# A change to a kernel

A Trainium2 kernel in raw Bass. Each change is traced through the code before it is run; then its result is given, and at the end why.

## The inputs

From the reference program:

~~~python
D_MODEL = 1024
BATCH = 1
SEQ = 256
DEPTH = 1
DEC_BATCH = 8
DEC_SEQ = 1
PAST_LEN = 2048
PAGE_SIZE = 128
N_BRANCH = 4
BR_WIDTH = D_MODEL // 2
N_GROUPS = 4
GROUP_CH = BR_WIDTH // N_GROUPS
CHUNK = 128
CONV_B_WIDTH = 3
POOL_WINDOWS = (2, 4, 8, 16)
POOL_STATE = max(POOL_WINDOWS) - 1
CONF_WIDTH = 31
N_EXPERTS = 64
TOP_K = 8
N_EXPERT_GROUPS = 8
TOPK_GROUPS = 4
D_EXPERT = D_MODEL // 4
D_SHARED = D_EXPERT
ROUTED_SCALE = 2.5
EPS = 1e-6
A_COLS = 2 * BR_WIDTH
B_COLS = 3 * BR_WIDTH
C_COLS = BR_WIDTH
D_COLS = 2 * BR_WIDTH
G_COLS = N_BRANCH * D_MODEL
IN_COLS = A_COLS + B_COLS + C_COLS + D_COLS + G_COLS
IN_SPLITS = (A_COLS, A_COLS + B_COLS, A_COLS + B_COLS + C_COLS, A_COLS + B_COLS + C_COLS + D_COLS)
kernel_name = "hybrid_gated_conv_pool_chunkmlp_moe_decoder_step"
~~~

The reference program's inputs, by name, type and shape:

~~~text
x_prompt: float32 [1, 256, 1024]
x_sample: float32 [8, 1, 1024]
state_conv: float32 [1, 8, 2, 512]
state_pool: float32 [1, 8, 15, 512]
state_conf: float32 [1, 8, 30, 512]
c_prompt: float32 [1, 1024]
c_sample: float32 [8, 1024]
ada_w: float32 [1, 1024, 6144]
ada_b: float32 [1, 6144]
norm1_g: float32 [1, 1024]
norm2_g: float32 [1, 1024]
w_in: float32 [1, 1024, 8192]
sgu_ln_g: float32 [1, 512]
sgu_ln_b: float32 [1, 512]
sgu_w: float32 [1, 4, 128, 128]
sgu_b: float32 [1, 4, 128]
conv_w: float32 [1, 3, 512]
pool_w: float32 [1, 4, 128, 128]
pool_scale: float32 [1, 512]
conf_w: float32 [1, 31, 512]
conf_b: float32 [1, 512]
conf_ln_g: float32 [1, 512]
conf_ln_b: float32 [1, 512]
w_branch: float32 [1, 4, 512, 1024]
w_out: float32 [1, 1024, 1024]
router_w: float32 [1, 1024, 64]
router_bias: float32 [1, 64]
e_gate: float32 [1, 64, 1024, 256]
e_up: float32 [1, 64, 1024, 256]
e_down: float32 [1, 64, 256, 1024]
s_gate: float32 [1, 1024, 256]
s_up: float32 [1, 1024, 256]
s_down: float32 [1, 256, 1024]
final_g: float32 [1024]
~~~

## The kernel

This version passes the check below. Parts that the changes do not touch are left out, as marked.

~~~python
from contextlib import ExitStack
import numpy as np
import concourse.bass as bass
from concourse import mybir
F32 = mybir.dt.float32
F32R = mybir.dt.float32r
I32 = mybir.dt.int32
ALU = mybir.AluOpType
ACT = mybir.ActivationFunctionType
AX = mybir.AxisListType
P = 128
D = 1024
KT = D // P
BR = D // 2
CT = BR // P
SEQ = 256
NS = 8
TOK = SEQ + NS
TILES = [(0, P), (P, P), (2 * P, NS)]
NC_ROWS = NS + 1
HC, HP, HF = 2, 15, 30
NE = 64
NG = 8
TOPG = 4
FE = D // 4
EPS = 1e-6
ROUTED_SCALE = 2.5
BLK = 512
UNIT = BLK // 2
RING = 4
NBANK = 8
R_CONFW, R_CONVW, R_CONFB, R_CLNG, R_CLNB, R_PSC, R_N1G = 0, 31, 34, 35, 36, 37, 38
NPROW = 40
BLOCKS = ([("ada", j) for j in range(4)]
# ... lines 35 to 38 left out
UNITS = [(kind, j, h) for kind, j in BLOCKS for h in range(2)]
UNIT_AT = {u: i for i, u in enumerate(UNITS)}
SPLIT = [u for u in UNITS if u[0] != "ada"]
SPLIT_AT = {u: i for i, u in enumerate(SPLIT)}
BR_ORDER = (2, 1, 0, 3)
MIX_ORDER = (2, 0, 1)
LIST_BANK = 7
def jobs_of_mixer():
    out = ["cT", "prow0", "wsT"]
    out += [("hist", n) for n in range(4)]
    for kind, j in BLOCKS:
# ... lines 50 to 85 left out
JOBS = jobs_of_mixer()
JOB = {name: i for i, name in enumerate(JOBS)}
FIRST_BANK = (LIST_BANK - JOB["lists"]) % NBANK
def bank_of(name):
    return (JOB[name] + FIRST_BANK) % NBANK, JOB[name] // NBANK
LAST_JOB = {}
for _kind, _j, _h in UNITS:
    if _kind == "ada":
        LAST_JOB[_kind, _j, _h] = ("ada", _j, _h)
    elif _kind == "br":
        LAST_JOB[_kind, _j, _h] = ("pr", _j, 4 * _h + 3)
    elif _kind == "out":
        LAST_JOB[_kind, _j, _h] = ("mix", MIX_ORDER[-1], _j)
    elif _j == 1:
        LAST_JOB[_kind, _j, _h] = ("v", _h, 2)
    elif _j < 8:
        LAST_JOB[_kind, _j, _h] = ("z", _j, 2 * _h + 1)
    else:
        LAST_JOB[_kind, _j, _h] = ("zg", (_j - 8) // 2, 4 * (_j % 2) + 2 * _h + 1)
BIG = 4096.0
CAP = P
ROUNDS = -(-TOK // CAP)
UNROLL = 4
NPARAM = 8
SLOTF = 2 * KT * FE + 2 * D
def bass_decoder_step(nc, x_prompt, x_sample, state_conv, state_pool, state_conf, c_prompt, c_sample,
# ... lines 112 to 117 left out
    with ExitStack() as ctx:
        def sb(name, shape, dt=F32):
            return ctx.enter_context(nc.sbuf_tensor(name, shape, dt))
        twins = {}
        def sb_twin(name, shape):
            t = sb(name, shape)
            at = nc.sbuf_base - 4 * int(np.prod(shape[1:]))
            twins[name] = nc.alloc_sbuf_tensor_at(name + "_r", shape, F32R, offset=at)
            return t
        def as_r(ap):
            return bass.AP(tensor=twins[ap.tensor.name], offset=ap.offset, ap=ap.ap)
        def sem(name):
            return ctx.enter_context(nc.semaphore(name))
        psum = ctx.enter_context(nc.psum_tensor("psum", [P, NBANK, 512], F32))
        wexp = sb_twin("wexp", [P, UNROLL, SLOTF])
        ring_room = wexp[:, 2:4, :].rearrange("p a n -> p (a n)").rearrange("p (s n) -> p s n", s=RING + 2)
        early = wexp[:, 0:2, :].rearrange("p a n -> p (a n)")
        used = [0]
        def take(n):
            at = used[0]
            used[0] += n
            assert used[0] <= 2 * SLOTF
            return early[:, at:at + n]
# ... lines 141 to 144 left out
        AT_GLUP = used[0]
        gluP = take(CT * (HF + TOK)).rearrange("p (c t) -> p c t", c=CT)
        zcP = take(CT * (HP + TOK)).rearrange("p (c t) -> p c t", c=CT)
        AT_CGP = used[0]
# ... lines 149 to 154 left out
        hT = sb_twin("hT", [P, KT, TOK])
        mod = sb("mod", [NC_ROWS, 4 * D])
        bc = sb("bc", [P, 4, D])
        mT = sb_twin("mT", [P, KT, TOK])
# ... lines 159 to 220 left out
        hT_hi = xnf[:, 784:784 + KT * TOK].rearrange("p (k t) -> p k t", k=KT)
        y_hi = early[:, AT_CGP:AT_CGP + CT * TOK].rearrange("p (c t) -> p c t", c=CT)
        m_hi = sg
        spare_hi = [early[:, AT_GLUP:AT_GLUP + KT * UNIT], early[:, AT_YBR1:AT_YBR1 + KT * UNIT]]
# ... lines 225 to 245 left out
        S = {n: sem(n) for n in names}
# ... lines 247 to 251 left out
        def col(c, r, n=P):
            return prm[0:n, c, r:r + 1]
        def await_full(eng, name):
            b, before = bank_of(name)
            eng.wait_ge(bank_full[b], before + 1)
            return psum[:, b, :]
        def free(ins, name):
            return ins.then_inc(bank_free[bank_of(name)[0]], 1)
        def await_freed(eng, name):
            b, before = bank_of(name)
            eng.wait_ge(bank_free[b], before + 1)
        def need(eng, sem_, value):
            if not isinstance(value, int) or value > 0:
                eng.wait_ge(sem_, value)
        def unit_source(kind, j, h):
            if kind == "br":
                return w_branch[0, j, :, h * BLK:(h + 1) * BLK].rearrange("(k p) n -> p k n", p=P)
            w = {"ada": ada_w, "win": w_in, "out": w_out}[kind]
            at = j * BLK + h * UNIT
            return w[0, :, at:at + UNIT].rearrange("(k p) n -> p k n", p=P)
        def unit_view(u):
            return ring_room[:, UNIT_AT[u] % RING, :].rearrange("p (k n) -> p k n", k=CT if u[0] == "br" else KT)
        def unit_hi(u):
            c = SPLIT_AT[u]
            spare = c - len(SPLIT) + 4
            room = spare_hi[spare] if spare in (0, 1) else ring_room[:, RING + c % 2, :]
            return room.rearrange("p (k n) -> p k n", k=CT if u[0] == "br" else KT)
        def await_unit(eng, u):
            i = UNIT_AT[u]
            eng.wait_ge(ring_full[i % RING], 16 * (i // RING + 1))
        w_gu = [wexp[:, s, 0:4096].rearrange("p (a k f) -> p k a f", a=2, k=KT) for s in range(UNROLL)]
        w_dn = [wexp[:, s, 4096:6144].rearrange("p (j n) -> p j n", j=2) for s in range(UNROLL)]
# ... lines 284 to 287 left out
        def extra_passes(eng, step):
            eng.wait_ge(S["cnt_ready"], 1)
            longest = eng.value_load(cnt_i[0:1, 0:1], min_val=0, max_val=TOK)
            with eng.If(longest > CAP):
                for r in range(1, ROUNDS):
                    with eng.Fori(0, NE) as e:
                        step(r, e, NE * (r - 1) + e)
        block = ctx.enter_context(nc.Block())
        @block.sync
        def _(sp):
            for i, u in enumerate(UNITS):
                if i >= RING:
                    await_full(sp, LAST_JOB[UNITS[i - RING]])
                sp.dma_start(unit_view(u), unit_source(*u)).then_inc(ring_full[i % RING], 16)
                if u == ("ada", 5, 1):
                    await_full(sp, "modT")
                    sp.dma_start(mod[:, :], ada_b[0:1, 2 * D:].to_broadcast([NC_ROWS, 4 * D])).then_inc(S["ld_mod2"], 16)
            sp.wait_ge(S["consts"], 2)
            for table in (y_even, y_odd):
                for t0, p, a in ((0, P, 2), (SEQ, NS, 1)):
                    sp.dma_start(table[t0:t0 + p * a].rearrange("(p a) (b c) -> p (a b) c", p=p, c=P),
                                 zeros[0:p, :].unsqueeze(1).to_broadcast([p, a * KT, P])).then_inc(S["tables_zero"], 16)
            await_full(sp, ("mix", MIX_ORDER[-1], 1))
            sp.dma_start(wexp[:, 1, 0:2048], s_gate[0].rearrange("(p k) f -> p (k f)", k=KT)).then_inc(S["sh_load"], 16)
            sp.dma_start(wexp[:, 1, 2048:4096], s_up[0].rearrange("(p k) f -> p (k f)", k=KT)).then_inc(S["sh_load"], 16)
            sp.dma_start(wexp[:, 1, 4096:6144], s_down[0].rearrange("(p j) n -> p (j n)", j=2)).then_inc(S["sh_load"], 16)
            def load_expert(e, s):
                sp.dma_start(wexp[:, s, 0:2048], gate_v[e]).then_inc(gu_full[s], 16)
                sp.dma_start(wexp[:, s, 2048:4096], up_v[e]).then_inc(gu_full[s], 16)
                sp.dma_start(wexp[:, s, 4096:6144], down_v[e]).then_inc(down_full[s], 16)
            load_expert(0, 0)
            load_expert(2, 2)
            load_expert(3, 3)
            await_full(sp, ("sy", 2, 1))
            load_expert(1, 1)
            with sp.Fori(1, NE // UNROLL) as i:
                for s in range(UNROLL):
                    sp.wait_ge(S["dn_done"], UNROLL * i + (s - 3))
                    for w, base, f, n in ((e_gate, 0, gu_full[s], 2048), (e_up, 2048, gu_full[s], 2048),
                                          (e_down, 4096, down_full[s], 2048)):
                        view = {0: gate_v, 2048: up_v, 4096: down_v}[base]
                        sp.dma_start(wexp[:, s, base:base + n], view[bass.ds(UNROLL * i + s, 1)].rearrange("e p n -> (e p) n")).then_inc(f, 16)
            def extra(r, e, n):
                sp.wait_ge(S["x_xt"], n + 1)
                for at, view in ((0, gate_v), (2048, up_v), (4096, down_v)):
                    sp.dma_start(wexp[:, 0, at:at + 2048], view[bass.ds(e, 1)].rearrange("e p n -> (e p) n")).then_inc(S["x_w"], 16)
            sp.wait_ge(S["dn_done"], NE)
            extra_passes(sp, extra)
            sp.wait_ge(S["moe_done"], 1)
            for t, (t0, n) in enumerate(TILES):
                for a, table in enumerate((y_even, y_odd)):
                    sp.dma_start(fin_y[0:n, t, a], table[t0:t0 + n]).then_inc(fin_ld[t], 16)
            for t, (t0, n) in enumerate(TILES):
                sp.wait_ge(S["fin_ready"], t + 1)
                dst = y_sample[:, 0, :] if t == 2 else y_prompt[0, t0:t0 + n, :]
                sp.dma_start(dst, x_sb[0:n, t, :]).then_inc(S["out_done"], 16)
            sp.wait_ge(S["out_done"], 3 * 16)
        @block.gpsimd
        def _(pool):
            n_chain = [0]
            def link(ins):
                n_chain[0] += 1
                ins.then_inc(S["pool_chain"], 1)
                pool.wait_ge(S["pool_chain"], n_chain[0])
# ... lines 352 to 385 left out
                g.dma_start(pool_s[0, :, 0:HP - 1, :], state_pool[0, :, 1:HP, :]).then_inc(S["states_done"], 16)
                g.dma_start(conf_s[0, :, 0:HF - 1, :], state_conf[0, :, 1:HF, :]).then_inc(S["states_done"], 16)
            for c, u in enumerate(SPLIT):
                pool.wait_ge(S["w_hi"], c + 1)
                g.tensor_tensor(out=as_r(unit_view(u)), in0=unit_view(u), in1=as_r(unit_hi(u)).bitcast(F32), op=ALU.subtract).then_inc(S["w_lo"], 1)
            for m, t in enumerate(MIX_ORDER):
                t0, n = TILES[t]
                pool.wait_ge(S["h2_ready"], m + 1)
# ... lines 394 to 400 left out
            def gather(i, j):
                e = UNROLL * i + j
                pool.wait_ge(S["lst_ready"], e + 1)
                need(pool, S["xt_done"], e - 3)
                pool.sem_inc(S["dma_may_go"], 1)
                g.indirect_dma_start(out=xg[j], out_offset=None, in_=h_table,
                                     in_offset=bass.IndirectOffsetOnAxis(ap=idx[:, j, 0:1].bitcast(mybir.dt.uint32), axis=0),
                                     bounds_check=last_token, oob_is_err=False).then_inc(gathered[j], 16)
            def scatter(i, j):
                e = UNROLL * i + j
                pool.wait_ge(S["scatter_row_ready"], e + 1)
                need(pool, scattered[j % 2], 16 * (2 * i + j // 2))
                pool.wait_ge(S["ys_act"], e + 1)
                pool.wait_ge(S["ys_dve"], e + 1)
                pool.sem_inc(S["dma_may_go"], 1)
                g.indirect_dma_start(out=(y_even, y_odd)[j % 2], out_offset=bass.IndirectOffsetOnAxis(ap=scatter_row[:, j, :].bitcast(mybir.dt.uint32), axis=0),
                                     in_=y_rows[:, j % 2, :], in_offset=None,
                                     bounds_check=last_token, oob_is_err=False, compute_op=ALU.add).then_inc(scattered[j % 2], 16)
            await_full(pool, ("h2T", MIX_ORDER[-1], 1))
            for j in range(UNROLL):
                gather(0, j)
            def body(i, first=False, last=False):
                for j in range(UNROLL):
                    if not (first and j == 0):
                        scatter(i if j else i - 1, (j - 1) % UNROLL)
                    if not last:
                        gather(i + 1, j)
# ... lines 428 to 434 left out
            def extra(r, e, n):
                pool.wait_ge(S["x_idx"], n + 1)
                pool.sem_inc(S["dma_may_go"], 1)
                g.indirect_dma_start(out=xg[0], out_offset=None, in_=h_table,
                                     in_offset=bass.IndirectOffsetOnAxis(ap=idx[:, 0, 0:1].bitcast(mybir.dt.uint32), axis=0),
                                     bounds_check=last_token, oob_is_err=False).then_inc(S["x_gat"], 16)
                pool.wait_ge(S["x_y"], n + 1)
                pool.sem_inc(S["dma_may_go"], 1)
                g.indirect_dma_start(out=y_even, out_offset=bass.IndirectOffsetOnAxis(ap=idx[:, 0, 0:1].bitcast(mybir.dt.uint32), axis=0),
                                     in_=y_rows[:, 0, :], in_offset=None,
                                     bounds_check=last_token, oob_is_err=False, compute_op=ALU.add).then_inc(S["x_sc"], 16)
                pool.wait_ge(S["x_sc"], 16 * n + 16)
# ... lines 447 to 456 left out
        def _(pe):
            mm = nc.tensor.matmul
            def claim(name):
                b, before = bank_of(name)
                need(pe, bank_free[b], before)
                return psum[:, b, :]
            def full(ins, name):
                ins.then_inc(bank_full[bank_of(name)[0]], 1)
            def parts(kind, j, h):
                u = kind, j, h
                pe.wait_ge(S["w_lo"], SPLIT_AT[u] + 1)
                return as_r(unit_hi(u)), as_r(unit_view(u))
            def mm3(out, a, b, start, stop):
                for x, y in ((0, 0), (0, 1), (1, 0)):
                    last = mm(out, a[x], b[y], start=start and x == y == 0, stop=stop and x == 1)
                return last
            def turn(out, src, rows):
                return nc.tensor.transpose(out, src, ident[0:rows, 0:rows])
# ... lines 475 to 490 left out
            for n, rows in enumerate((NS * HC, NS * HP, 4 * HF, 4 * HF)):
# ... lines 492 to 494 left out
                full(last, ("hist", n))
            def ada(j):
                await_freed(pe, "cT")
                for h in range(2):
                    await_unit(pe, ("ada", j, h))
                    w = unit_view(("ada", j, h))
                    out = claim(("ada", j, h))
                    for k in range(KT):
                        last = mm(out[0:NC_ROWS, 0:UNIT], cT[:, k, :], w[:, k, :], start=(k == 0), stop=(k == KT - 1))
                    full(last, ("ada", j, h))
            for j in range(4):
                ada(j)
            out = claim("modT")
            await_freed(pe, ("ada", 3, 1))
            for k in range(2 * KT):
                last = turn(out[:, k * NC_ROWS:(k + 1) * NC_ROWS], mod[:, k * P:(k + 1) * P], NC_ROWS)
# ... lines 511 to 518 left out
            for half in range(2):
                w = parts("win", 1, half)
                for t, (t0, n) in enumerate(TILES):
                    out = claim(("v", half, t))
                    for k in range(KT):
                        h = [as_r(hT_hi[:, k, t0:t0 + n]), as_r(hT[:, k, t0:t0 + n])]
                        last = mm3(out[0:n, 0:UNIT], h, [x[:, k, :] for x in w], start=(k == 0), stop=(k == KT - 1))
                    full(last, ("v", half, t))
            def columns(j, names):
                for c, name in enumerate(names):
                    if c % 2 == 0:
                        w = parts("win", j, c // 2)
                    out = claim(name)
                    at = c % 2 * P
                    for k in range(KT):
                        last = mm3(out[:, 0:TOK], [x[:, k, at:at + P] for x in w], [as_r(hT_hi[:, k, :]), as_r(hT[:, k, :])],
                                   start=(k == 0), stop=(k == KT - 1))
                    full(last, name)
            def state(name, made_of, src, at, n):
                await_freed(pe, made_of)
                out = claim(name)
                for c in range(CT):
                    last = turn(out[0:n, c * P:(c + 1) * P], src[:, c, at:at + n], P)
                full(last, name)
# ... lines 543 to 563 left out
            for j in range(4, 12):
                ada(j)
                if j % 2:
                    i = (j - 5) // 2
                    await_freed(pe, ("ada", j, 1))
                    if i == 2:
                        pe.wait_ge(S["g2_rows"], 1)
# ... lines 571 to 574 left out
            for n, k in enumerate(BR_ORDER):
                if k == 0:
                    pe.wait_ge(S["dconv_ready"], 1)
                    out = claim("cmean")
                    for c in range(CT):
# ... lines 580 to 588 left out
                    columns(8 + 2 * k + half, [("zg", k, 4 * half + c) for c in range(CT)])
                pe.wait_ge(S["y_split"], n + 1)
                for d in range(KT):
                    if d % 4 == 0:
                        w = parts("br", k, d // 4)
                    out = claim(("pr", k, d))
                    at = d % 4 * P
                    for c in range(CT):
                        last = mm3(out[:, 0:TOK], [x[:, c, at:at + P] for x in w], [as_r(y_hi[:, c, :]), as_r(ybr[:, k, c, :])],
                                   start=(c == 0), stop=(c == CT - 1))
                    full(last, ("pr", k, d))
            pe.wait_ge(S["m_split"], KT)
            def turn_h(t):
                t0, n = TILES[t]
                pe.wait_ge(S["h2_ready"], MIX_ORDER.index(t) + 1)
                for h in range(2):
                    out = claim(("h2T", t, h))
                    for k in range(4 * h, 4 * h + 4):
                        last = turn(out[:, (k % 4) * n:(k % 4 + 1) * n], xn[0:n, t, k:D:KT], n)
                    full(last, ("h2T", t, h))
            for m, t in enumerate(MIX_ORDER):
                t0, n = TILES[t]
                for j in range(2):
                    out = claim(("mix", t, j))
                    for h in range(2):
                        w = parts("out", j, h)
                        for k in range(KT):
                            last = mm3(out[0:n, h * UNIT:(h + 1) * UNIT], [as_r(m_hi[:, k, t0:t0 + n]), as_r(mT[:, k, t0:t0 + n])],
                                       [x[:, k, :] for x in w], start=(k == 0), stop=(k == KT - 1))
                    full(last, ("mix", t, j))
                if m:
                    turn_h(MIX_ORDER[m - 1])
# ... lines 621 to 644 left out
            def token_list(i, j):
                e = UNROLL * i + j
                pe.wait_ge(S["oh_ready"], e + 1)
                need(pe, S["lst_ready"], e)
                for t in range(3):
                    rhs = tab[:, t, :, :].rearrange("p e c -> p (e c)")
                    rhs = rhs[:, 2 * e:2 * e + 2] if isinstance(e, int) else rhs[:, bass.ds(2 * e, 2)]
                    last = mm(psum[:, LIST_BANK, 0:2], oh[:, j % 2, t, :], rhs, start=(t == 0), stop=(t == 2))
                last.then_inc(S["list_done"], 1)
# ... lines 654 to 666 left out
            def turn_rows(i, j):
                e = UNROLL * i + j
                pe.wait_ge(gathered[j], 16 * (i + 1))
                need(pe, S["xgt_act"], e)
                need(pe, S["xgt_dve"], e)
                for k in range(KT):
                    last = turn(psum[:, 5 + k // 4, (k % 4) * P:(k % 4 + 1) * P], xg[j][:, k:D:KT], P)
                last.then_inc(S["xt_done"], 1)
            def up(i, j, ks):
                e = UNROLL * i + j
                if ks[0] == 0:
                    pe.wait_ge(gu_full[j], 32 * (i + 1))
                    pe.wait_ge(S["xgt_act"], e + 1)
                    pe.wait_ge(S["xgt_dve"], e + 1)
                    need(pe, S["act_ready"], e - 1)
                for k in ks:
                    last = mm(psum[:, j % 2, :], xgT[:, j % 2, k, :], w_gu[j][:, k], start=(k == 0), stop=(k == KT - 1))
                if ks[-1] == KT - 1:
                    last.then_inc(S["gu_done"], 1)
            def turn_act(i, j):
                e = UNROLL * i + j
                pe.wait_ge(S["act_ready"], e + 1)
                need(pe, S["actT_ready"], e)
                for h in range(2):
                    last = turn(psum[:, 2, h * P:(h + 1) * P], act[:, j % 2, h:FE:2], P)
                last.then_inc(S["tact_done"], 1)
            def down(i, j):
                e = UNROLL * i + j
                pe.wait_ge(S["actT_ready"], e + 1)
                pe.wait_ge(down_full[j], 16 * (i + 1))
                need(pe, S["ys_act"], e)
                need(pe, S["ys_dve"], e)
                for h in range(2):
                    for f in range(2):
                        last = mm(psum[:, 3 + h, :], actT[:, j % 2, f, :], w_dn[j][:, f, h * BLK:(h + 1) * BLK],
                                  start=(f == 0), stop=(f == 1))
                last.then_inc(S["dn_done"], 1)
# ... lines 704 to 750 left out
        def _(ac):
            n_chain = [0]
            def link(ins):
                n_chain[0] += 1
                ins.then_inc(S["act_chain"], 1)
                ac.wait_ge(S["act_chain"], n_chain[0])
            def load(dst, src, name):
                ac.dma_start(dst, src).then_inc(S[name], 16)
            F = nc.scalar.activation
# ... lines 760 to 785 left out
            def row_norm(src_sem, value, done):
                ac.wait_ge(src_sem, value)
                for t, (t0, n) in enumerate(TILES):
                    last = F(xn[0:n, t, :], x_sb[0:n, t, :], ACT.Square, accum_out=st[0:n, t, 0:1])
                link(last)
                F(st[:, :, 1], st[:, :, 0], ACT.Sqrt, scale=1.0 / D, bias=epsc[:, 0:1]).then_inc(done, 1)
            ac.wait_ge(S["consts"], 2)
            row_norm(S["ld_x"], 32, S["x_sq"])
            def split_hi(u):
                c = SPLIT_AT[u]
                await_unit(ac, u)
                if u == ("out", 0, 0):
                    ac.wait_ge(S["dconv_ready"], 1)
                elif u == ("out", 0, 1):
                    await_full(ac, ("pr", 1, KT - 1))
                elif u[0] == "out":
                    await_full(ac, LAST_JOB[SPLIT[c - 4]])
                elif c >= 2:
                    await_full(ac, LAST_JOB[SPLIT[c - 2]])
                F(as_r(unit_hi(u)), unit_view(u), ACT.Copy).then_inc(S["w_hi"], 1)
            def while_pe_on(kind, j, h):
                c = SPLIT_AT[kind, j, h]
                if 0 < c < len(SPLIT) - 1 and (kind, j, h) not in (("win", 0, 1), ("win", 12, 0)):
                    split_hi(SPLIT[c + 1])
            split_hi(SPLIT[0])
            split_hi(SPLIT[1])
            await_full(ac, ("hT", KT - 1))
            for k in range(KT):
                ac.wait_ge(S["h_ready"], k + 1)
                F(as_r(hT_hi[:, k, :]), hT[:, k, :], ACT.Copy).then_inc(S["h_hi"], 1)
            for half in range(2):
                while_pe_on("win", 1, half)
                for t, (t0, n) in enumerate(TILES):
                    b = await_full(ac, ("v", half, t))
                    free(F(v_sb[0:n, t, half * UNIT:(half + 1) * UNIT], b[0:n, 0:UNIT], ACT.Gelu), ("v", half, t))
            ac.wait_ge(S["v_mean"], 1)
            F(st[:, :, 6], st[:, :, 5], ACT.Sqrt, bias=epsc[:, 0:1]).then_inc(S["v_std"], 1)
            def z_out(j, func, dst, reader):
                for c in range(CT):
                    if c % 2 == 0:
                        while_pe_on("win", j, c // 2)
                    b = await_full(ac, ("z", j, c))
                    if reader:
                        await_freed(ac, ("z", reader, c))
                    free(F(dst(c), b[:, 0:TOK], func), ("z", j, c))
            def state_rows(name, rows, h, prompt, sample):
                b = await_full(ac, name)
                free(F(rows[0:h + NS, :], b[0:h + NS, :], ACT.Copy), name)
                await_freed(ac, name)
                ac.dma_start(prompt[0, 0], rows[0:h, :]).then_inc(S["st_stored"], 16)
                ac.dma_start(sample[0, :, h - 1, :], rows[h:h + NS, :]).then_inc(S["st_stored"], 16)
            z_out(7, ACT.Sigmoid, lambda c: tmpT[:, c, :], None)
            ac.wait_ge(S["v_ready"], 1)
            ac.dma_start(chunk_v_s[0, :, 0, :], v_sb[0:NS, 2, :]).then_inc(S["v_stored"], 16)
            for half in range(2):
                while_pe_on("win", 6, half)
            state_rows("st_conf", st_conf, HF, conf_p, conf_s)
            z_out(3, ACT.Copy, lambda c: tmpT[:, c, :], 6)
            for half in range(2):
                while_pe_on("win", 4, half)
            state_rows("st_conv", st_conv, HC, conv_p, conv_s)
            z_out(5, ACT.Copy, lambda c: zcP[:, c, HP:], None)
            for half in range(2):
                while_pe_on("win", 2, half)
            state_rows("st_pool", st_pool, HP, pool_p, pool_s)
            z_out(0, ACT.Gelu, lambda c: tmpT[:, c, :], 4)
            def spread_out(i):
                for h in range(2):
                    b = await_full(ac, ("bc", i, h))
                    if i in (1, 3):
                        ac.wait_ge(S["st_stored"], 6 * 16)
                    free(F(bc[:, i, h * BLK:(h + 1) * BLK], b[:, :], ACT.Copy), ("bc", i, h))
            for i in range(3):
                spread_out(i)
            split_hi(("win", 12, 0))
            split_hi(("win", 12, 1))
            spread_out(3)
            def split_y(n, k):
                if n == 0:
                    await_freed(ac, ("pw", CT - 1))
                else:
                    await_full(ac, ("pr", BR_ORDER[n - 1], KT - 1))
                if k == 1:
                    await_freed(ac, ("z", 2, CT - 1))
                elif k != 2:
                    ac.wait_ge(S["ya_ready" if k == 0 else "yd_ready"], CT)
                F(as_r(y_hi), ybr[:, k], ACT.Copy).then_inc(S["y_hi_ready"], 1)
            for n, k in enumerate(BR_ORDER):
                if k == 0:
# ... lines 875 to 881 left out
                        F(ybr[:, 3, c, :], dcv[:, c, :], ACT.Silu, scale=col(c, R_CLNG), bias=col(c, R_CLNB)).then_inc(S["yd_ready"], 1)
                split_y(n, k)
                for d in range(KT):
                    if d % 2 == 0:
                        while_pe_on("win", 8 + 2 * k + d // 4, d // 2 % 2)
                    b = await_full(ac, ("zg", k, d))
                    if n:
                        await_freed(ac, ("pr", BR_ORDER[n - 1], d))
                    free(F(sg[:, d, :], b[:, 0:TOK], ACT.Sigmoid), ("zg", k, d))
                for half in range(2):
                    while_pe_on("br", k, half)
            split_hi(("out", 0, 1))
            for half in range(2):
                for d in range(4 * half, 4 * half + 4):
                    ac.wait_ge(S["mrg_ready"], d + 1)
                    F(as_r(m_hi[:, d, :]), mT[:, d, :], ACT.Copy).then_inc(S["m_hi_ready"], 1)
                split_hi(("out", 1, half))
            def h2_out(t):
                t0, n = TILES[t]
                for h in range(2):
                    b = await_full(ac, ("h2T", t, h))
                    free(F(hT[:, 4 * h:4 * h + 4, t0:t0 + n], b[:, 0:4 * n].rearrange("p (k c) -> p k c", k=4), ACT.Copy), ("h2T", t, h))
# ... lines 904 to 922 left out
            def rows_out(i, j):
                e = UNROLL * i + j
                ac.wait_ge(S["xt_done"], e + 1)
                need(ac, S["gu_done"], e - 1)
                F(xgT[:, j % 2, 0:4, :], psum[:, 5, :].rearrange("p (k c) -> p k c", k=4), ACT.Copy).then_inc(S["xgt_act"], 1)
            def act_turned(i, j):
                e = UNROLL * i + j
                ac.wait_ge(S["tact_done"], e + 1)
                need(ac, S["dn_done"], e - 1)
                F(actT[:, j % 2], psum[:, 2, 0:2 * P].rearrange("p (h c) -> p h c", h=2), ACT.Copy).then_inc(S["actT_ready"], 1)
            def y_out(i, j):
                e = UNROLL * i + j
                ac.wait_ge(S["dn_done"], e + 1)
                need(ac, scattered[j % 2], 16 * (2 * i + j // 2))
                F(y_rows[:, j % 2, 0:BLK], psum[:, 3, :], ACT.Copy).then_inc(S["ys_act"], 1)
            def body(i, first=False, last=False):
                for j in range(UNROLL):
# ... lines 940 to 958 left out
            def extra(r, e, n):
                ac.wait_ge(S["x_gu"], n + 1)
                F(silu[:, 0, :], psum[:, 0, 0:FE], ACT.Silu).then_inc(S["x_silu"], 1)
                ac.wait_ge(S["x_tact"], n + 1)
                F(actT[:, 0], psum[:, 2, 0:2 * P].rearrange("p (h c) -> p h c", h=2), ACT.Copy).then_inc(S["x_actT"], 1)
            extra_passes(ac, extra)
            for t, (t0, n) in enumerate(TILES):
# ... lines 966 to 969 left out
        def _(ve):
            n_chain = [0]
            V = nc.vector
            def mark(ins):
                n_chain[0] += 1
                ins.then_inc(S["dve_chain"], 1)
                return n_chain[0]
            def link(ins):
                ve.wait_ge(S["dve_chain"], mark(ins))
# ... lines 979 to 987 left out
            for t, (t0, n) in enumerate(TILES):
                V.tensor_scalar(xn[0:n, t, :], x_sb[0:n, t, :], st[0:n, t, 2:3], None, ALU.mult).then_inc(S["x_norm"], 1)
            b = await_full(ve, "cT")
            free(V.tensor_copy(cT[:].rearrange("p k r -> p (k r)"), b[:, 0:KT * NC_ROWS]), "cT")
# ... lines 992 to 1005 left out
            def ada_out(j):
                for h in range(2):
                    b = await_full(ve, ("ada", j, h))
                    at = (j if j < 4 else j - 4) * BLK + h * UNIT
                    free(V.tensor_tensor(mod[:, at:at + UNIT], b[0:NC_ROWS, 0:UNIT], mod[:, at:at + UNIT], ALU.add), ("ada", j, h))
# ... lines 1011 to 1021 left out
            for k in range(KT):
                b = await_full(ve, ("hT", k))
                V.tensor_scalar(hT[:, k, 0:SEQ], b[:, 0:SEQ], G1[:, k, NS:NC_ROWS], S1[:, k, NS:NC_ROWS], ALU.mult, ALU.add)
                free(V.tensor_tensor(hT[:, k, SEQ:TOK], b[:, SEQ:TOK], G1[:, k, 0:NS], ALU.mult), ("hT", k))
                await_freed(ve, ("hT", k))
                V.tensor_tensor(hT[:, k, SEQ:TOK], hT[:, k, SEQ:TOK], S1[:, k, 0:NS], ALU.add).then_inc(S["h_ready"], 1)
            for k in range(KT):
                ve.wait_ge(S["h_hi"], k + 1)
                V.tensor_tensor(as_r(hT[:, k, :]), hT[:, k, :], as_r(hT_hi[:, k, :]).bitcast(F32), ALU.subtract).then_inc(S["h_split"], 1)
            for t, (t0, n) in enumerate(TILES):
                await_freed(ve, ("v", 0, t))
# ... lines 1033 to 1064 left out
            for c in range(CT):
# ... lines 1066 to 1083 left out
                link(V.tensor_tensor(part, part, new, ALU.add))
                V.scalar_tensor_tensor(ybr[:, 2, c, SEQ:], part, 1.0 / win, new, ALU.mult, ALU.subtract).then_inc(S["pooled_ready"], 1)
            for c in range(CT):
                b = await_full(ve, ("z", 2, c))
# ... lines 1088 to 1100 left out
            def conf_taps(h0, h1):
                for h in range(h0, h1):
                    for c in range(CT):
                        w = col(c, R_CONFW + h)
                        if h == 0:
                            taps[c] = mark(V.tensor_scalar(dcv[:, c, 0:SEQ], gluP[:, c, 0:SEQ], w, col(c, R_CONFB), ALU.mult, ALU.add))
                        else:
                            ve.wait_ge(S["dve_chain"], taps[c])
                            taps[c] = mark(V.scalar_tensor_tensor(dcv[:, c, 0:SEQ], gluP[:, c, h:h + SEQ], w, dcv[:, c, 0:SEQ], ALU.mult, ALU.add))
            for j in range(4, 12):
# ... lines 1111 to 1113 left out
                if j == 9:
                    await_freed(ve, ("ada", 9, 1))
                    V.scalar_tensor_tensor(mod[:, 2 * D:3 * D], mod[:, 2 * D:3 * D], 1.0, bc[0:NC_ROWS, 2, :], ALU.add, ALU.mult).then_inc(S["g2_rows"], 1)
                conf_taps(4 * (j - 4), min(4 * (j - 3), HF + 1))
            for c in range(CT):
# ... lines 1119 to 1122 left out
                last = V.tensor_scalar(dcv[:, c, SEQ:], dcv[:, c, SEQ:], col(c, R_CONFB), None, ALU.add)
            last.then_inc(S["dconv_ready"], 1)
            for n, k in enumerate(BR_ORDER):
                if k == 0:
# ... lines 1127 to 1139 left out
                        free(V.tensor_tensor(mT[:, d, :], b[:, 0:TOK], sg[:, d, :], ALU.mult), ("pr", k, d))
                    else:
                        free(V.tensor_tensor(sg[:, d, :], b[:, 0:TOK], sg[:, d, :], ALU.mult), ("pr", k, d))
# ... lines 1143 to 1153 left out
            def rows_of(i, t, n, a, b):
                return mod[0:n, i * D + a:i * D + b] if t == 2 else bc[0:n, i, a:b]
# ... lines 1156 to 1162 left out
                    free(V.tensor_tensor(xn[0:n, t, a], b[0:n, :], rows_of(0, t, n, a.start, a.stop), ALU.mult), ("mix", t, j))
# ... lines 1164 to 1212 left out
            def one_hot(i, j):
                e = UNROLL * i + j
                need(ve, S["list_done"], e - 1)
                for t in range(3):
                    p = posm[:, t, e:e + 1] if isinstance(e, int) else posm[:, t, bass.ds(e, 1)]
                    last = V.tensor_scalar(oh[:, j % 2, t, :], iota_f[:], p, None, ALU.is_equal)
                last.then_inc(S["oh_ready"], 1)
            def list_out(i, j):
                e = UNROLL * i + j
                ve.wait_ge(S["list_done"], e + 1)
                need(ve, S["scatter_row_ready"], e - 3)
                need(ve, S["act_ready"], e - 3)
                V.tensor_scalar(idx[:, j, :], psum[:, LIST_BANK, 0:1], BIG, None, ALU.add)
                V.tensor_copy(gcol[:, j, :], psum[:, LIST_BANK, 1:2]).then_inc(S["lst_ready"], 1)
            def keep_scatter_row(i, j):
                e = UNROLL * i + j
                ve.wait_ge(S["lst_ready"], e + 1)
                need(ve, scattered[j % 2], 16 * (2 * i + j // 2 - 1))
                V.tensor_copy(scatter_row[:, j, :], idx[:, j, :]).then_inc(S["scatter_row_ready"], 1)
            def rows_out(i, j):
                e = UNROLL * i + j
                ve.wait_ge(S["xt_done"], e + 1)
                need(ve, S["gu_done"], e - 1)
                V.tensor_copy(xgT[:, j % 2, 4:8, :], psum[:, 6, :].rearrange("p (k c) -> p k c", k=4)).then_inc(S["xgt_dve"], 1)
            def gated(i, j):
                e = UNROLL * i + j
                ve.wait_ge(S["silu_ready"], e + 1)
                need(ve, S["tact_done"], e - 1)
                V.scalar_tensor_tensor(act[:, j % 2, :], psum[:, j % 2, FE:2 * FE], gcol[:, j, :], silu[:, j % 2, :],
                                       ALU.mult, ALU.mult).then_inc(S["act_ready"], 1)
            def y_out(i, j):
                e = UNROLL * i + j
                ve.wait_ge(S["dn_done"], e + 1)
                need(ve, scattered[j % 2], 16 * (2 * i + j // 2))
                V.tensor_copy(y_rows[:, j % 2, BLK:2 * BLK], psum[:, 4, :]).then_inc(S["ys_dve"], 1)
# ... lines 1248 to 1311 left out
_INS = ["x_prompt", "x_sample", "state_conv", "state_pool", "state_conf", "c_prompt", "c_sample",
# ... lines 1313 to 1316 left out
_OUTS = [(1, SEQ, D), (NS, 1, D), (1, 1, HC, BR), (1, 1, HP, BR), (1, 1, HF, BR),
         (1, NS, HC, BR), (1, NS, HP, BR), (1, NS, HF, BR), (1, NS, 1, BR)]
def kernel(**inputs):
# ... lines 1320 to 1323 left out
    for name in _INS:
        a = np.ascontiguousarray(inputs[name])
        arrays[f"in_{name}"] = a
        args.append(nc.dram_tensor(f"in_{name}", a.shape, F32, kind="ExternalInput").ap())
    for i, shape in enumerate(_OUTS):
        args.append(nc.dram_tensor(f"out_{i}", shape, F32, kind="ExternalOutput").ap())
    args.append(nc.dram_tensor("h_table", (TOK, D), F32, kind="Internal").ap())
    args.append(nc.dram_tensor("y_even", (TOK, D), F32, kind="Internal").ap())
    args.append(nc.dram_tensor("y_odd", (TOK, D), F32, kind="Internal").ap())
# ... lines 1333 to 1336 left out
~~~

## The check

Each version is built for the chip and then run in the instruction-level simulator with its race detector on. The run must end, and the outputs must be finite and agree with the reference within bounds. A version can fail by a data race, a semaphore race, a deadlock, NaN or inf, wrong values, a read of memory that it has not written, or a refusal by the build. The simulator fills memory that was never written with NaN and refuses most reads of bytes that still belong to an earlier tile.

## Change 1, to the kernel above

~~~diff
--- before.py
+++ after.py
@@ -40,6 +40,7 @@
 UNIT_AT = {u: i for i, u in enumerate(UNITS)}
 SPLIT = [u for u in UNITS if u[0] != "ada"]
 SPLIT_AT = {u: i for i, u in enumerate(SPLIT)}
+AHEAD = 4
 BR_ORDER = (2, 1, 0, 3)
 MIX_ORDER = (2, 0, 1)
 LIST_BANK = 7
@@ -88,20 +89,19 @@
 FIRST_BANK = (LIST_BANK - JOB["lists"]) % NBANK
 def bank_of(name):
     return (JOB[name] + FIRST_BANK) % NBANK, JOB[name] // NBANK
-LAST_JOB = {}
-for _kind, _j, _h in UNITS:
-    if _kind == "ada":
-        LAST_JOB[_kind, _j, _h] = ("ada", _j, _h)
-    elif _kind == "br":
-        LAST_JOB[_kind, _j, _h] = ("pr", _j, 4 * _h + 3)
-    elif _kind == "out":
-        LAST_JOB[_kind, _j, _h] = ("mix", MIX_ORDER[-1], _j)
-    elif _j == 1:
-        LAST_JOB[_kind, _j, _h] = ("v", _h, 2)
-    elif _j < 8:
-        LAST_JOB[_kind, _j, _h] = ("z", _j, 2 * _h + 1)
-    else:
-        LAST_JOB[_kind, _j, _h] = ("zg", (_j - 8) // 2, 4 * (_j % 2) + 2 * _h + 1)
+def last_job(u, q):
+    kind, j, h = u
+    if kind == "ada":
+        return "ada", j, h
+    if kind == "br":
+        return "pr", j, 4 * h + 2 * q + 1
+    if kind == "out":
+        return "mix", MIX_ORDER[-1], j
+    if j == 1:
+        return "v", h, 2
+    if j < 8:
+        return "z", j, 2 * h + q
+    return "zg", (j - 8) // 2, 4 * (j % 2) + 2 * h + q
 BIG = 4096.0
 CAP = P
 ROUNDS = -(-TOK // CAP)
@@ -276,6 +276,9 @@
             spare = c - len(SPLIT) + 4
             room = spare_hi[spare] if spare in (0, 1) else ring_room[:, RING + c % 2, :]
             return room.rearrange("p (k n) -> p k n", k=CT if u[0] == "br" else KT)
+        def quarter(view, q):
+            n = view.shape[2] // 2
+            return view[:, :, q * n:(q + 1) * n]
         def await_unit(eng, u):
             i = UNIT_AT[u]
             eng.wait_ge(ring_full[i % RING], 16 * (i // RING + 1))
@@ -297,7 +300,7 @@
         def _(sp):
             for i, u in enumerate(UNITS):
                 if i >= RING:
-                    await_full(sp, LAST_JOB[UNITS[i - RING]])
+                    await_full(sp, last_job(UNITS[i - RING], 1))
                 sp.dma_start(unit_view(u), unit_source(*u)).then_inc(ring_full[i % RING], 16)
                 if u == ("ada", 5, 1):
                     await_full(sp, "modT")
@@ -386,8 +389,10 @@
                 g.dma_start(pool_s[0, :, 0:HP - 1, :], state_pool[0, :, 1:HP, :]).then_inc(S["states_done"], 16)
                 g.dma_start(conf_s[0, :, 0:HF - 1, :], state_conf[0, :, 1:HF, :]).then_inc(S["states_done"], 16)
             for c, u in enumerate(SPLIT):
-                pool.wait_ge(S["w_hi"], c + 1)
-                g.tensor_tensor(out=as_r(unit_view(u)), in0=unit_view(u), in1=as_r(unit_hi(u)).bitcast(F32), op=ALU.subtract).then_inc(S["w_lo"], 1)
+                for q in range(2):
+                    w, hi = quarter(unit_view(u), q), quarter(unit_hi(u), q)
+                    pool.wait_ge(S["w_hi"], 2 * c + q + 1)
+                    g.tensor_tensor(out=as_r(w), in0=w, in1=as_r(hi).bitcast(F32), op=ALU.subtract).then_inc(S["w_lo"], 1)
             for m, t in enumerate(MIX_ORDER):
                 t0, n = TILES[t]
                 pool.wait_ge(S["h2_ready"], m + 1)
@@ -462,9 +467,9 @@
                 return psum[:, b, :]
             def full(ins, name):
                 ins.then_inc(bank_full[bank_of(name)[0]], 1)
-            def parts(kind, j, h):
+            def parts(kind, j, h, q=1):
                 u = kind, j, h
-                pe.wait_ge(S["w_lo"], SPLIT_AT[u] + 1)
+                pe.wait_ge(S["w_lo"], 2 * SPLIT_AT[u] + q + 1)
                 return as_r(unit_hi(u)), as_r(unit_view(u))
             def mm3(out, a, b, start, stop):
                 for x, y in ((0, 0), (0, 1), (1, 0)):
@@ -526,8 +531,7 @@
                     full(last, ("v", half, t))
             def columns(j, names):
                 for c, name in enumerate(names):
-                    if c % 2 == 0:
-                        w = parts("win", j, c // 2)
+                    w = parts("win", j, c // 2, c % 2)
                     out = claim(name)
                     at = c % 2 * P
                     for k in range(KT):
@@ -589,8 +593,7 @@
                     columns(8 + 2 * k + half, [("zg", k, 4 * half + c) for c in range(CT)])
                 pe.wait_ge(S["y_split"], n + 1)
                 for d in range(KT):
-                    if d % 4 == 0:
-                        w = parts("br", k, d // 4)
+                    w = parts("br", k, d // 4, d // 2 % 2)
                     out = claim(("pr", k, d))
                     at = d % 4 * P
                     for c in range(CT):
@@ -791,30 +794,32 @@
                 F(st[:, :, 1], st[:, :, 0], ACT.Sqrt, scale=1.0 / D, bias=epsc[:, 0:1]).then_inc(done, 1)
             ac.wait_ge(S["consts"], 2)
             row_norm(S["ld_x"], 32, S["x_sq"])
-            def split_hi(u):
-                c = SPLIT_AT[u]
-                await_unit(ac, u)
-                if u == ("out", 0, 0):
-                    ac.wait_ge(S["dconv_ready"], 1)
-                elif u == ("out", 0, 1):
-                    await_full(ac, ("pr", 1, KT - 1))
-                elif u[0] == "out":
-                    await_full(ac, LAST_JOB[SPLIT[c - 4]])
-                elif c >= 2:
-                    await_full(ac, LAST_JOB[SPLIT[c - 2]])
-                F(as_r(unit_hi(u)), unit_view(u), ACT.Copy).then_inc(S["w_hi"], 1)
-            def while_pe_on(kind, j, h):
-                c = SPLIT_AT[kind, j, h]
-                if 0 < c < len(SPLIT) - 1 and (kind, j, h) not in (("win", 0, 1), ("win", 12, 0)):
-                    split_hi(SPLIT[c + 1])
-            split_hi(SPLIT[0])
-            split_hi(SPLIT[1])
+            n_split = [0]
+            before_ada = 2 * SPLIT_AT["win", 12, 0]
+            def split_until(end):
+                for m in range(n_split[0], min(end, 2 * len(SPLIT))):
+                    u, q = SPLIT[m // 2], m % 2
+                    if q == 0:
+                        await_unit(ac, u)
+                    if u == ("out", 0, 0):
+                        ac.wait_ge(S["dconv_ready"], 1)
+                    elif u == ("out", 0, 1):
+                        await_full(ac, ("pr", 1, KT - 1))
+                    elif m >= AHEAD:
+                        held = SPLIT[m // 2 - (4 if u[0] == "out" else 2)]
+                        await_full(ac, last_job(held, q))
+                    F(as_r(quarter(unit_hi(u), q)), quarter(unit_view(u), q), ACT.Copy).then_inc(S["w_hi"], 1)
+                n_split[0] = max(n_split[0], end)
+            def while_pe_on(kind, j, h, q):
+                m = 2 * SPLIT_AT[kind, j, h] + q
+                split_until(min(m + AHEAD, before_ada) if m < before_ada else m + AHEAD)
+            split_until(AHEAD)
             await_full(ac, ("hT", KT - 1))
             for k in range(KT):
                 ac.wait_ge(S["h_ready"], k + 1)
                 F(as_r(hT_hi[:, k, :]), hT[:, k, :], ACT.Copy).then_inc(S["h_hi"], 1)
             for half in range(2):
-                while_pe_on("win", 1, half)
+                while_pe_on("win", 1, half, 0)
                 for t, (t0, n) in enumerate(TILES):
                     b = await_full(ac, ("v", half, t))
                     free(F(v_sb[0:n, t, half * UNIT:(half + 1) * UNIT], b[0:n, 0:UNIT], ACT.Gelu), ("v", half, t))
@@ -822,8 +827,7 @@
             F(st[:, :, 6], st[:, :, 5], ACT.Sqrt, bias=epsc[:, 0:1]).then_inc(S["v_std"], 1)
             def z_out(j, func, dst, reader):
                 for c in range(CT):
-                    if c % 2 == 0:
-                        while_pe_on("win", j, c // 2)
+                    while_pe_on("win", j, c // 2, c % 2)
                     b = await_full(ac, ("z", j, c))
                     if reader:
                         await_freed(ac, ("z", reader, c))
@@ -837,16 +841,16 @@
             z_out(7, ACT.Sigmoid, lambda c: tmpT[:, c, :], None)
             ac.wait_ge(S["v_ready"], 1)
             ac.dma_start(chunk_v_s[0, :, 0, :], v_sb[0:NS, 2, :]).then_inc(S["v_stored"], 16)
-            for half in range(2):
-                while_pe_on("win", 6, half)
+            for c in range(CT):
+                while_pe_on("win", 6, c // 2, c % 2)
             state_rows("st_conf", st_conf, HF, conf_p, conf_s)
             z_out(3, ACT.Copy, lambda c: tmpT[:, c, :], 6)
-            for half in range(2):
-                while_pe_on("win", 4, half)
+            for c in range(CT):
+                while_pe_on("win", 4, c // 2, c % 2)
             state_rows("st_conv", st_conv, HC, conv_p, conv_s)
             z_out(5, ACT.Copy, lambda c: zcP[:, c, HP:], None)
-            for half in range(2):
-                while_pe_on("win", 2, half)
+            for c in range(CT):
+                while_pe_on("win", 2, c // 2, c % 2)
             state_rows("st_pool", st_pool, HP, pool_p, pool_s)
             z_out(0, ACT.Gelu, lambda c: tmpT[:, c, :], 4)
             def spread_out(i):
@@ -857,8 +861,7 @@
                     free(F(bc[:, i, h * BLK:(h + 1) * BLK], b[:, :], ACT.Copy), ("bc", i, h))
             for i in range(3):
                 spread_out(i)
-            split_hi(("win", 12, 0))
-            split_hi(("win", 12, 1))
+            split_until(before_ada + AHEAD)
             spread_out(3)
             def split_y(n, k):
                 if n == 0:
@@ -882,20 +885,19 @@
                         F(ybr[:, 3, c, :], dcv[:, c, :], ACT.Silu, scale=col(c, R_CLNG), bias=col(c, R_CLNB)).then_inc(S["yd_ready"], 1)
                 split_y(n, k)
                 for d in range(KT):
-                    if d % 2 == 0:
-                        while_pe_on("win", 8 + 2 * k + d // 4, d // 2 % 2)
+                    while_pe_on("win", 8 + 2 * k + d // 4, d // 2 % 2, d % 2)
                     b = await_full(ac, ("zg", k, d))
                     if n:
                         await_freed(ac, ("pr", BR_ORDER[n - 1], d))
                     free(F(sg[:, d, :], b[:, 0:TOK], ACT.Sigmoid), ("zg", k, d))
-                for half in range(2):
-                    while_pe_on("br", k, half)
-            split_hi(("out", 0, 1))
+                for q in range(4):
+                    while_pe_on("br", k, q // 2, q % 2)
+            split_until(2 * SPLIT_AT["out", 1, 0])
             for half in range(2):
                 for d in range(4 * half, 4 * half + 4):
                     ac.wait_ge(S["mrg_ready"], d + 1)
                     F(as_r(m_hi[:, d, :]), mT[:, d, :], ACT.Copy).then_inc(S["m_hi_ready"], 1)
-                split_hi(("out", 1, half))
+                split_until(2 * SPLIT_AT["out", 1, half] + 2)
             def h2_out(t):
                 t0, n = TILES[t]
                 for h in range(2):
~~~

### Trace

**1. The diff, hunk by hunk.**
- `AHEAD = 4`: a look-ahead counted in half-units.
- `LAST_JOB` becomes `last_job(u, q)`: the last PE job reading half `q` of a unit; with `q=1` it gives the old values.
- `quarter(view, q)`: columns `q*n:(q+1)*n` of the third axis.
- SP: `last_job(..., 1)` guards ring slot reuse.
- Pool: two subtractions per unit; waits `w_hi >= 2c+q+1`; `w_lo` rises twice per unit.
- PE: `parts(..., q=1)` waits `w_lo >= 2c+q+1`; `columns` and the branch loop wait per half.
- ACT: `split_until` and a four-argument `while_pe_on` replace `split_hi`; each Copy writes half a hi room. Callers pass half indices.

**2. SP guard.** `last_job(u, 1)` gives br `4h+3`, z `2h+1`, zg `4*(j%2)+2h+1`, identical to the old table. A ring slot is still overwritten only after both halves of the old unit have been read. The ring itself is closed.

**3. Counts.** Does each `w_lo` threshold have a producer? ACT increments `w_hi` once per half in order m = 0, 1, 2...; Pool waits 2c+q+1 = m+1 and increments `w_lo`. PE's threshold is m+1. For v and out jobs, q defaults to 1, so the whole unit is waited for. Each semaphore has one incrementing engine in queue order, so no wait is met by a different increment.

**4. First trips on ACT.** `split_until(AHEAD)` does m = 0..3 (units 0 and 1) with no room guard; the hi rooms are fresh for them. `while_pe_on("win", 1, 0, 0)` has m=0, end 4: nothing. Half 1 has m=2, end 6: m=4, 5 wait for `("v",0,2)`, already awaited by the Gelu loop. Then z 7 at c=0 has m=4, end 8: m=6, 7 wait for `("v",1,2)`. At c=1, m=5, end 9: m=8 waits for `last_job(SPLIT[2], 0)` = `("z",7,0)`. No wait points at a job that needs this very half. The `split_y` and `out` waits look no further ahead either: at `br` 3 the ends reach 81 and 83, covering `out` 0.

**5. Is reuse of a hi room safe within the first win blocks?** Room `RING + c % 2` is shared by c and c-2. With both units win, the view is [128, 8, 256]; half q is columns 128q..128q+127 of each k. PE jobs of half 0 read `at = c % 2 * P` = 0..127, job of half 1 reads 128..255. Writing half 0 after the half-0 job is finished leaves the other half untouched. PE finishing its half-0 job also implies Pool's half-0 subtract, through `w_lo`. Closed by the layout equality and `await_full(ac, last_job(held, q))`.

**6. Is the same true when a br unit follows a win unit in a room?** `unit_hi` rearranges with `k=CT if u[0] == "br" else KT`. A room holds 2048 floats. For br it is [128, 4, 512], and half 0 is columns 0..255, so flat floats 0..255, 512..767, 1024..1279, 1536..1791. In the win layout those floats are k = 0, 2, 4, 6 with all 256 columns: both win halves. So half 0 of br and half 0 of win are different byte sets.

**7. Which units meet.** The `BLOCKS` line is partly left out, but PE consumes `columns(8 + 2*k + half, ...)` for both halves and then `parts("br", k, ...)`, with `BR_ORDER` beginning at 2. The units are win 12 (two), win 13 (two), br 2 (two). Thus c(br 2,0) - 2 = c(win 13,0), in the same room.

**8. Run by hand at k = 2.** Let M = 2*SPLIT_AT(win 13,0). At d=4 ACT calls with m=M, end M+4: halves through win 13,1 half 1. It then awaits `("zg",2,4)` and writes `sg`. At d=5, m=M+1, end M+5: half M+4 is (br 2,0) q=0. `await_unit` needs its DMA, which SP issues after the job of the unit four back, win 12,0: `("zg",2,1)`, long done. The guard is `held = SPLIT[m // 2 - 2]` = win 13,0 with q=0: `last_job` = `("zg", 2, 4)`. That is already full, so ACT issues the Copy into flat floats 0..255 and so on.

**9. Who reads those bytes then?** PE job `("zg",2,5)` has `c=1` in its `columns` call, `at = 128`, and streams `w[:, k, 128:256]` of win 13,0's hi for k = 0..7, 24 matmuls. ACT has not awaited `("zg",2,5)`: that `await_full` comes after `while_pe_on` in the d=5 trip. PE needs only a claimed bank and `w_lo >= M+2` for it, neither depending on ACT's new Copy. Pool's subtract for half 1 reads the same hi columns and also is not implied by job 4, which waited only `w_lo >= M+1`.

**10. Does another wait order them?** The removed code waited `LAST_JOB[SPLIT[c-2]]` = `("zg",2,5)` for the whole br unit. The DMA's wait covers win 12, not 13. `free(F(sg...))` at d=4 goes from ACT to PE, not back. No printed edge makes job 5 finish before the Copy. The engines are separate instruction streams, synchronised only through semaphores, as the Trainium skill's architecture page says.

**11. Remaining transitions.** From br to win the mismatch reverses: win 10 half 0 writes columns 0..127 of every k, which includes floats of br half 1 (odd k), guarded only by pr 1 of that unit. Another exposed write of the same sort. For out 1,0 the held unit is br 3,0; the preceding `mrg_ready` waits for d = 0..3 cover all four of its pr jobs, so that case closes.

**12. Operands and build.** Sliced ACT and Pool views are still three-dimensional SBUF patterns, and no new memory is taken. `as_r` keeps `ap.offset` and `ap.ap`, so a slice maps correctly.

**13. Weighing.** No wait cycle appears in the traced trips. The certain fault is ACT writing the hi room of win 13,0 for br 2,0 with no order against PE's reads in `("zg",2,5)`. Wrong weights could result too, but the detector should meet the unordered access first. The forecast is a data race.

Verdict before the run: it fails with a data race (chance of passing: 4 in 100).

### Result

The version failed with a data race.

~~~text
RaceCondition: Single-core race (core 0)
WRITE(wexp_r_49) without proper synchronization with prior op READ(wexp_r_49) which is Pool instruction #70, but this WRITE is only synchronized with Pool instructions through #69.
Prior Instruction I-438 :  PL TensorTensor wait:S[w_hi]>=38 out=[dt.float32r@wexp_r_49_set+16512:[[24576, 128], [256, 8], [1, 128]]] in=[dt.float32@wexp_set+16512:[[24576, 128], [256, 8], [1, 128]], dt.float32@wexp_r_49_set+20608:[[24576, 128], [256, 8], [1, 128]]] op=AluOpType.subtract  update:S[w_lo]++1
Current Instruction I-4805 : ACT Activation wait:S[bank_full7]>=13 out=[dt.float32r@wexp_r_49_set+20480:[[24576, 128], [512, 4], [1, 256]]] in=[dt.float32@wexp_set+12288:[[24576, 128], [512, 4], [1, 256]], 0, 1, 0] func=ActivationFunctionType.Copy  update:S[w_hi]++1
~~~

## Trying a fix

Steps 8 and 9 found this. Pool's `w_hi>=38` subtraction is half 37, the second of win 13,0, reading from 20608; ACT's Copy of (br 2,0) half 0 at 20480 waits only for ("zg",2,4). Between kinds, the wait must cover both old halves.

~~~diff
--- before.py
+++ after.py
@@ -808,5 +808,5 @@
                     elif m >= AHEAD:
                         held = SPLIT[m // 2 - (4 if u[0] == "out" else 2)]
-                        await_full(ac, last_job(held, q))
+                        await_full(ac, last_job(held, q if held[0] == u[0] else 1))
                     F(as_r(quarter(unit_hi(u), q)), quarter(unit_view(u), q), ACT.Copy).then_inc(S["w_hi"], 1)
                 n_split[0] = max(n_split[0], end)
~~~

Where the kind changes, ACT now waits for the old unit's last job, which follows both Pool halves through `w_lo`; this also covers br to win and br to out. The wait for ("zg",2,5) needs only halves already split and banks freed earlier, and the wait for ("pr",2,3) needs those and `y_split`, for which ACT has already raised `y_hi_ready`, so no cycle appears. The longest new wait, ("pr",2,7) before win 10,1, is alike. What remains is a second fault in left-out lines that count `w_hi` or `w_lo`. Chance of passing: 88 in 100.

The patched version passed the check.

The run confirms that waiting for `last_job(held, 1)` where the kind changes closes the reported pair and leaves no deadlock in the simulator; the patched version was not run on a chip. It cures the fault, since each half there overlaps both old halves. It gives up the half-unit head start of a first half at the changes from win to br and from br to win. No run tested the br-to-win or br-to-out wait alone.

## Why change 1 failed

A half may be refilled once every reader of its bytes is done. Waiting on the same half of the old unit is enough where that half held all the bytes to be written, as it does between two units of one layout; otherwise the readers of the other half must be ordered before the write too. The rule follows from the two access patterns in the message. Before the change, `LAST_JOB[SPLIT[c - 2]]` waited for the whole old unit, and so for its subtraction, of which there was then one per unit. The Trainium skill's architecture page calls unsynchronised access to the same memory a real hazard, so a chip could use overwritten weights.

The trace in hindsight. The right cause was reached. Steps 6 and 8 decided it, and step 9 also named the reported pair, "Pool's subtract for half 1"; PE's reads in `("zg", 2, 5)` are a likely second conflict. The result confirms the unit order that step 7 partly inferred from left-out `BLOCKS`.

Step 4's "ends reach 81 and 83, covering `out` 0" is false: the br 3 ends are 80 to 83, so m=83, half 1 of `("out", 0, 1)`, waits for `split_until(2 * SPLIT_AT["out", 1, 0])`, end 84. Step 9's "streams" is false: `w` is the stationary operand. Of its 24 matmuls only 16 read the hi room, since `mm3` takes `a[0]` twice and `a[1]` once per k.

Step 11's br-to-win exposure was never reported by a run; the patched version waits for both halves there too. Its `mrg_ready` closure rests on a left-out producer; the patched version no longer needs it, as ACT itself waits for `("pr", 3, 3)` before the first half of `("out", 1, 0)`.

To carry over. When a buffer's reuse wait is narrowed from a whole unit to a half, compare the bytes that the new half writes with the bytes of each half of the previous occupant, and check that every earlier reader of the written bytes is ordered before the write. Different layouts are allowed where the wait covers both old halves, as in the patch.
